# A change to a kernel

A Trainium2 kernel in Tile. Each change is traced through the code before it is run; then its result is given, and at the end why.

## The inputs

From the reference program:

~~~python
D_MODEL = 1024
BATCH = 1
SEQ = 1024
DEPTH = 1
N_MIXERS = 2
N_FNET_LAYERS = (DEPTH + N_MIXERS - 1) // N_MIXERS
N_SSD_LAYERS = DEPTH // N_MIXERS
LN_EPS = 1e-5
DEEPNORM_ALPHA = (2.0 * DEPTH) ** 0.25
DEEPNORM_BETA = (8.0 * DEPTH) ** -0.25
FN_WIDTH = D_MODEL
FN_GROUPS = 8
FN_GROUP_DIM = FN_WIDTH // FN_GROUPS
SSM_EXPAND = 2
D_INNER = SSM_EXPAND * D_MODEL
HEAD_DIM = 64
N_SSM_HEADS = D_INNER // HEAD_DIM
SSM_GROUPS = 8
HEADS_PER_GROUP = N_SSM_HEADS // SSM_GROUPS
D_STATE = 128
SSM_CONV = 5
CHUNK = 128
CONV_DIM = D_INNER + 2 * SSM_GROUPS * D_STATE
D_IN_PROJ = D_INNER + CONV_DIM + 2 * N_SSM_HEADS
D_FF = 2816
FF_CONV = 3
kernel_name = "bidir_fnet_ssd_hybrid_deepnorm"
~~~

The reference program's inputs, by name, type and shape:

~~~text
x: float32 [1, 1024, 1024]
emb_ln_g: float32 [1024]
emb_ln_b: float32 [1024]
fn_w_in: float32 [1, 1024, 1024]
fn_b_in: float32 [1, 1024]
fn_w_out: float32 [1, 1024, 1024]
fn_b_out: float32 [1, 1024]
ssd_w_in: float32 [0, 1024, 6208]
ssd_conv_w: float32 [0, 5, 4096]
ssd_conv_b: float32 [0, 4096]
ssd_a_log_fwd: float32 [0, 32]
ssd_a_log_bwd: float32 [0, 32]
ssd_dt_bias_fwd: float32 [0, 32]
ssd_dt_bias_bwd: float32 [0, 32]
ssd_d: float32 [0, 32]
ssd_norm_g: float32 [0, 2048]
ssd_w_out: float32 [0, 2048, 1024]
ln_tok_g: float32 [1, 1024]
ln_tok_b: float32 [1, 1024]
ff_w_up: float32 [1, 1024, 5632]
ff_conv_w: float32 [1, 3, 5632]
ff_conv_b: float32 [1, 5632]
ff_w_down: float32 [1, 2816, 1024]
ln_ffn_g: float32 [1, 1024]
ln_ffn_b: float32 [1, 1024]
~~~

## The kernel

This version passes the check below.

~~~python
import math
from contextlib import ExitStack
import numpy as np
import concourse.bass as bass
import concourse.tile as tile
from concourse import mybir
from concourse._compat import with_exitstack
F32 = mybir.dt.float32
F32R = mybir.dt.float32r
AF = mybir.ActivationFunctionType
ALU = mybir.AluOpType
P = 128
SEQ = 1024
D = 1024
KT = D // P
G = 8
GD = 128
DFF = 2816
NF = DFF // P
HALF = 512
NFREQ = 514
EPS = 1e-5
ALPHA = 2.0 ** 0.25
def parts(v):
    w = np.ascontiguousarray(v, np.float64).astype(np.float32)
    u = w.view(np.uint32).astype(np.uint64)
    u = (u + 0x7FF + ((u >> 12) & 1)) & 0xFFFFF000
    hi = u.astype(np.uint32).view(np.float32)
    return hi, (np.asarray(v, np.float64) - hi).astype(np.float32)
def constants():
    j = np.arange(1, 64)
    d = np.arange(GD)
    s = 1.0 / math.sqrt(GD)
    ang = 2.0 * np.pi * ((d[:, None] * j[None, :]) % GD) / GD
    ctab = np.concatenate(
        [np.cos(ang), np.ones((GD, 1)), np.where(d % 2 == 0, 1.0, -1.0)[:, None], np.sin(ang)], axis=1
    ) * s
    n = np.arange(HALF)
    k = np.arange(HALF + 1)
    a2 = 2.0 * np.pi * ((n[:, None] * k[None, :]) % SEQ) / SEQ
    cc = np.zeros((HALF, NFREQ))
    cc[:, : HALF + 1] = np.cos(a2) / 32.0
    ss = np.sin(a2[:, :HALF]) / 32.0
    ss[:, 0] = 0.0
    ss[0] = 0.0
    alt = np.zeros((P, NFREQ))
    alt[0, : HALF + 1] = np.where(k % 2 == 0, -1.0, 1.0) / 32.0
    for r in (32, 64, 96):
        alt[r] = alt[0]
    dlt = np.zeros((40, 2))
    dlt[:8, 0] = 32.0
    dlt[32:40, 0] = 32.0
    msk = np.zeros((8, 520))
    for g in range(8):
        msk[g, 2 * g : 2 * g + 2] = 1.0
        msk[g, 16 + 63 * g : 16 + 63 * (g + 1)] = 1.0
    m0 = np.ones((P, 1))
    m0[0] = 0.0
    small = np.concatenate([ctab, np.eye(P), m0, np.full((P, 2), -0.5)], axis=1)
    f = np.float32
    return {
        "c_small": small.astype(f),
        "c_cos": np.stack([v.reshape(4, P, NFREQ) for v in parts(cc)], axis=2),
        "c_sin": np.stack([v.reshape(4, P, HALF) for v in parts(ss)], axis=2),
        "c_alt": alt.astype(f),
        "c_dlt": dlt.astype(f),
        "c_msk": msk.astype(f),
    }
def row_order():
    t = np.arange(HALF)
    r = (SEQ - t) % SEQ
    r[0] = HALF
    return np.concatenate([t, r])
def layout(inp):
    a = {}
    a["x"] = inp["x"][0][row_order()].reshape(8, P, D)
    a["winT"] = inp["fn_w_in"][0].T.reshape(G, GD, D)
    wo = inp["fn_w_out"][0].reshape(G, GD, D)
    a["w1"] = wo[:, 1:64].reshape(4, 126, D)
    a["w2"] = wo[:, :64:-1].reshape(4, 126, D)
    e = wo[:, 0:65:64].reshape(16, D)
    we = np.zeros((80, D), e.dtype)
    for r in (0, 32, 64):
        we[r : r + 16] = e
    a["we"] = we
    up = inp["ff_w_up"][0].reshape(2, KT // 2, P, 2, NF, P)
    a["wup"] = up.transpose(4, 3, 2, 0, 1, 5).reshape(NF, 2, P, D)
    a["wd"] = inp["ff_w_down"][0].reshape(NF, P, D)
    cw = np.concatenate([inp["ff_conv_w"][0], inp["ff_conv_b"][0][None]], axis=0).reshape(4, 2, NF, P)
    a["cols"] = np.concatenate(
        [
            inp["emb_ln_g"].reshape(KT, P).T,
            inp["fn_b_in"][0].reshape(G, P).T,
            inp["ln_tok_g"][0].reshape(KT, P).T,
            inp["ln_tok_b"][0].reshape(KT, P).T,
            cw.transpose(3, 2, 1, 0).reshape(P, NF * 8),
        ],
        axis=1,
    )
    a["rows"] = np.stack(
        [
            inp["emb_ln_g"],
            inp["emb_ln_b"],
            inp["fn_b_out"][0],
            inp["ln_tok_g"][0],
            inp["ln_tok_b"][0],
            inp["ln_ffn_g"][0],
            inp["ln_ffn_b"][0],
        ]
    ).reshape(7, 1, D)
    a.update(constants())
    return {k: np.ascontiguousarray(v) for k, v in a.items()}
@with_exitstack
def encoder_layer(ctx: ExitStack, tc: tile.TileContext, a, out: bass.AP):
    nc = tc.nc
    cpool = ctx.enter_context(tc.tile_pool(name="cpool", bufs=1))
    pool = ctx.enter_context(tc.tile_pool(name="pool", bufs=1))
    ps = ctx.enter_context(tc.tile_pool(name="ps", bufs=8, space=bass.MemoryType.PSUM))
    dram = ctx.enter_context(tc.tile_pool(name="dram", bufs=1, space=bass.MemoryType.DRAM))
    N4, N2 = 46, 7
    def t4(shape, dt, name):
        return pool.tile(shape, dt, name=name, tag="t4", bufs=N4)
    def t2(shape, dt, name):
        return pool.tile(shape, dt, name=name, tag="t2", bufs=N2)
    def st(shape, dt, name):
        return pool.tile(shape, dt, name=name, tag="small", bufs=24)
    def bank(name):
        return ps.tile([P, 512], F32, name=name, tag="bank")
    def raw(ap):
        return ap.bitcast(F32)
    def flat(ap):
        return ap.rearrange("p a b -> p (a b)")
    def lows(lo, src, hi, eng=nc.vector):
        eng.tensor_tensor(out=lo, in0=src, in1=raw(hi), op=ALU.subtract)
    def split(hi, lo, src, eng=nc.vector):
        nc.scalar.copy(out=hi, in_=src)
        lows(lo, src, hi, eng)
    def mm3(outs, lh, ll, rh, rl, first, last, **kw):
        n = len(outs)
        for i in range(n):
            nc.tensor.matmul(outs[i], ll, rh[i], start=first, stop=False, **kw)
        for i in range(n):
            nc.tensor.matmul(outs[i], lh, rl[i], start=False, stop=False, **kw)
        for i in range(n):
            nc.tensor.matmul(outs[i], lh, rh[i], start=False, stop=last, **kw)
    hs = (slice(0, 512), slice(512, 1024))
    small = cpool.tile([P, 2 * P + 3], F32, name="small")
    nc.sync.dma_start(out=small, in_=a["c_small"])
    dft = small[:, 0:P]
    ident = small[:, P : 2 * P]
    m0 = small[:, 2 * P : 2 * P + 1]
    mhalf = small[:, 2 * P + 1 : 2 * P + 3]
    cols = cpool.tile([P, 32 + NF * 8], F32, name="cols")
    nc.sync.dma_start(out=cols, in_=a["cols"])
    def row(i, name):
        t = t4([P, D], F32, name)
        nc.sync.dma_start(out=t, in_=a["rows"][i].broadcast_to([P, D]))
        return t
    def stats(x, name, out):
        bs = st([P, 2, 6], F32, name + "bs")
        for h in range(2):
            nc.vector.bn_stats(out=bs[:, h], in_=x[:, hs[h]])
        nc.vector.bn_aggr(out=out, in_=bs)
    def rstd(mv, name):
        n = mv.shape[1]
        v = st([P, n], F32, name + "v")
        rs = st([P, n], F32, name + "rs")
        nc.vector.tensor_scalar(out=v, in0=mv[:, :, 1], scalar1=EPS, scalar2=None, op0=ALU.add)
        nc.gpsimd.tensor_tensor(out=rs, in0=v, in1=mhalf[:, 0:n], op=ALU.pow)
        return rs
    def center(x, mv, rs, q):
        nc.vector.tensor_scalar(
            out=x, in0=x, scalar1=mv[:, q, 0:1], scalar2=rs[:, q : q + 1], op0=ALU.subtract, op1=ALU.mult
        )
    xt = [None] * 8
    def load_x(i):
        xt[i] = t4([P, D], F32, f"x{i}")
        nc.sync.dma_start(out=xt[i], in_=a["x"][i])
    winT = []
    def load_win(g):
        t = t4([P, D], F32, f"winT{g}")
        nc.sync.dma_start(out=t, in_=a["winT"][g])
        winT.append(t)
    for g in range(4):
        load_win(g)
    load_x(0)
    load_x(4)
    for g in range(4, 8):
        load_win(g)
    load_x(1)
    load_x(5)
    embb = row(1, "embb")
    for i in range(2, 4):
        load_x(i)
        load_x(4 + i)
    eo = [None] * 4
    hT = [None] * 4
    gT = [None] * 4
    mvs = [None] * 8
    def pair_stats(t):
        mv = st([P, 2, 2], F32, f"mv{t}")
        for q in range(2):
            stats(xt[t + 4 * q], f"x{t}{q}", mv[:, q])
        mvs[t] = mv, rstd(mv, f"x{t}")
    def pair_center(t):
        f, r = xt[t], xt[4 + t]
        center(f, *mvs[t], 0)
        center(r, *mvs[t], 1)
        e = t4([P, D], F32, f"e{t}")
        o = t4([P, D], F32, f"o{t}")
        if t == 0:
            nc.vector.scalar_tensor_tensor(out=e, in0=r, scalar=m0, in1=f, op0=ALU.mult, op1=ALU.add)
            nc.vector.scalar_tensor_tensor(out=o, in0=f, scalar=m0, in1=r, op0=ALU.mult, op1=ALU.subtract)
        else:
            nc.vector.tensor_tensor(out=e, in0=f, in1=r, op=ALU.add)
            nc.gpsimd.tensor_tensor(out=o, in0=f, in1=r, op=ALU.subtract)
        eo[t] = (e, o)
        hT[t] = [[t4([P, KT, P], F32R, f"hT{t}{z}{l}") for l in range(2)] for z in range(2)]
    def turn(t, z):
        for q in range(2):
            b = bank(f"tr{t}{z}{q}")
            for i in range(4):
                c0 = (q * 4 + i) * P
                nc.tensor.transpose(out=b[:, i * P : (i + 1) * P], in_=eo[t][z][:, c0 : c0 + P], identity=ident)
            k = slice(4 * q, 4 * q + 4)
            split(flat(hT[t][z][0][:, k]), flat(hT[t][z][1][:, k]), b)
    def residual(t):
        for i in (t, 4 + t):
            nc.vector.tensor_tensor(out=xt[i], in0=xt[i], in1=embg, op=ALU.mult)
            nc.gpsimd.tensor_tensor(out=xt[i], in0=xt[i], in1=bout, op=ALU.add)
    wph = [t4([P, D], F32R, f"wph{kt}") for kt in range(KT)]
    wpl = [t4([P, D], F32R, f"wpl{kt}") for kt in range(KT)]
    wps = {}
    def project(kt, g):
        if g % 4 == 0:
            wps[kt] = bank(f"wps{g}{kt}")
        q = g % 4
        nc.tensor.matmul(
            wps[kt][:, q * P : (q + 1) * P], winT[g][:, kt * P : (kt + 1) * P], dft, start=True, stop=True
        )
    def project_done(kt, half, via_pool):
        b, c, sc = wps[kt], hs[half], cols[:, kt : kt + 1]
        nc.scalar.activation(out=wph[kt][:, c], in_=b, func=AF.Identity, scale=sc)
        if via_pool:
            v = t2([P, 512], F32, f"wpv{kt}")
            nc.scalar.activation(out=v, in_=b, func=AF.Identity, scale=sc)
            nc.gpsimd.tensor_tensor(out=wpl[kt][:, c], in0=v, in1=raw(wph[kt][:, c]), op=ALU.subtract)
        else:
            nc.vector.scalar_tensor_tensor(
                out=wpl[kt][:, c], in0=b, scalar=sc, in1=raw(wph[kt][:, c]), op0=ALU.mult, op1=ALU.subtract
            )
    def groups_of(w):
        return w.rearrange("p (g c) -> p g c", c=P)
    def spread(dst, src, q):
        m = slice(16 + 252 * q, 16 + 252 * (q + 1))
        e = slice(8 * q, 8 * q + 8)
        return (
            (dst[:, m].rearrange("p (g c) -> p g c", c=63), src[:, :, 0:63]),
            (dst[:, e].rearrange("p (g c) -> p g c", c=2), src[:, :, 63:65]),
        )
    def even_part(b):
        return b[:, 0:264].rearrange("p (g c) -> p g c", c=66)
    def mix_even(t):
        g = [t4([P, 2, 520], F32R, f"ge{t}"), t4([P, 2, 504], F32R, f"go{t}")]
        gT[t] = g
        be = [bank(f"be{t}{q}") for q in range(2)]
        he, hl = hT[t][0]
        for kt in range(KT):
            mm3(
                [even_part(x) for x in be],
                he[:, kt],
                hl[:, kt],
                [groups_of(wph[kt])[:, 4 * q : 4 * q + 4, 0:66] for q in range(2)],
                [groups_of(wpl[kt])[:, 4 * q : 4 * q + 4, 0:66] for q in range(2)],
                kt == 0,
                kt == KT - 1,
            )
        def done():
            for q in range(2):
                src = even_part(be[q])
                for hi, sr in spread(g[0][:, 0], src, q):
                    nc.scalar.copy(out=hi, in_=sr)
                for (hi, sr), (lo, _) in zip(spread(g[0][:, 0], src, q), spread(g[0][:, 1], src, q)):
                    lows(lo, sr, hi)
        return done
    def mix_odd(t):
        g = gT[t][1]
        bo = bank(f"bo{t}")
        ho, hl = hT[t][1]
        b3 = bo.rearrange("p (g c) -> p g c", c=64)
        for kt in range(KT):
            mm3(
                [b3],
                ho[:, kt],
                hl[:, kt],
                [groups_of(wph[kt])[:, :, 64:128]],
                [groups_of(wpl[kt])[:, :, 64:128]],
                kt == 0,
                kt == KT - 1,
            )
        def done():
            g3 = [g[:, l].rearrange("p (g c) -> p g c", c=63) for l in range(2)]
            split(g3[0], g3[1], b3[:, :, 1:64])
        return done
    hx = t2([P, KT, 65], F32R, "hx")
    ex = t2([P, 520], F32R, "ex")
    nc.gpsimd.memset(raw(hx), 0.0)
    nc.gpsimd.memset(raw(ex), 0.0)
    def mid_row():
        bx = [bank(f"bx{q}") for q in range(2)]
        for kt in range(KT):
            for l, w in enumerate((wph[kt], wpl[kt])):
                for q in range(2):
                    nc.tensor.matmul(
                        even_part(bx[q])[0:65],
                        hx[:, kt],
                        groups_of(w)[:, 4 * q : 4 * q + 4, 0:66],
                        start=kt == 0 and l == 0,
                        stop=kt == KT - 1 and l == 1,
                    )
        return bx
    def mid_done(bx):
        for r0 in (0, 64):
            for q in range(2):
                src = even_part(bx[q])[r0 : r0 + 1]
                for (hi, sr), (lo, _) in zip(
                    spread(ex[r0 : r0 + 1], src, q), spread(ex[r0 + 32 : r0 + 33], src, q)
                ):
                    split(hi, lo, sr)
    bT = cpool.tile([P, G], F32, name="bT")
    def bias_mul(g):
        nc.gpsimd.tensor_tensor(out=winT[g], in0=winT[g], in1=embb, op=ALU.mult)
    def bias_sum(g):
        nc.scalar.activation(out=winT[g], in_=winT[g], func=AF.Identity, accum_out=bT[:, g : g + 1])
    b8 = t2([40, 520], F32R, "b8")
    def bias_block():
        nc.vector.tensor_tensor(out=bT, in0=bT, in1=cols[:, 8:16], op=ALU.add)
        bb = bank("bb")
        nc.tensor.matmul(bb[:8, :P], bT, dft, start=True, stop=True)
        bs8 = t2([8, P], F32, "bs8")
        nc.scalar.copy(out=bs8, in_=bb[:8, :P])
        msk = t2([8, 520], F32, "msk")
        nc.sync.dma_start(out=msk, in_=a["c_msk"])
        nc.gpsimd.memset(raw(b8), 0.0)
        b8f = t2([8, 520], F32, "b8f")
        for w0, cw, s0 in ((0, 2, 63), (16, 63, 0)):
            m = slice(w0, w0 + 8 * cw)
            nc.vector.tensor_tensor(
                out=b8f[:, m].rearrange("p (g c) -> p g c", c=cw),
                in0=msk[:, m].rearrange("p (g c) -> p g c", c=cw),
                in1=bs8[:, s0 : s0 + cw].unsqueeze(1).broadcast_to([8, 8, cw]),
                op=ALU.mult,
            )
        nc.scalar.copy(out=b8[0:8], in_=b8f)
        lows(b8[32:40], b8f, b8[0:8])
    def table(name, src, n):
        tiles = []
        for t in range(4):
            tt = t4([P, 2, n], F32R, f"{name}{t}")
            nc.gpsimd.dma_start(out=tt, in_=src[t])
            tiles.append(tt)
        return tiles
    for g in range(4):
        for kt in range(KT):
            project(kt, g)
    pair_stats(0)
    for kt in range(KT):
        project_done(kt, 0, kt > 2)
    pair_center(0)
    for g in range(4, 7):
        for kt in range(4):
            project(kt, g)
    pair_stats(1)
    turn(0, 0)
    for kt in range(4):
        project(kt, 7)
    for kt in range(4):
        project_done(kt, 1, False)
    turn(0, 1)
    for kt in range(4, 8):
        for g in range(4, 8):
            project(kt, g)
        project_done(kt, 1, False)
    for g in range(2):
        bias_mul(g)
    pair_center(1)
    for l in range(2):
        nc.scalar.copy(out=hx[:, :, 64 * l : 64 * l + 1], in_=raw(hT[0][1][l][:, :, 0:1]))
    for t in range(4):
        de = mix_even(t)
        if t < 2:
            pair_stats(t + 2)
            for g in range(4 * t + 2, min(4 * t + 6, 8)):
                bias_mul(g)
        if t < 3:
            turn(t + 1, 0)
        de()
        if t < 2:
            pair_center(t + 2)
        do = mix_odd(t)
        if t < 3:
            turn(t + 1, 1)
        do()
        if t < 2:
            for g in range(4 * t, 4 * t + 4):
                bias_sum(g)
        if t == 0:
            embg = row(0, "embg")
            bout = row(2, "bout")
        if t == 1:
            alt = t2([P, NFREQ], F32R, "alt")
            nc.gpsimd.dma_start(out=alt, in_=a["c_alt"])
            dlt = cpool.tile([40, 2], F32R, name="dlt")
            nc.gpsimd.dma_start(out=dlt, in_=a["c_dlt"])
            ctab = table("ct", a["c_cos"], NFREQ)
            nc.scalar.mul(embg, embg, ALPHA)
            nc.vector.scalar_tensor_tensor(out=bout, in0=embb, scalar=ALPHA, in1=bout, op0=ALU.mult, op1=ALU.add)
        if t == 2:
            bx0 = mid_row()
            bias_block()
            mid_done(bx0)
            pte = t2([80, NFREQ], F32R, "pte")
            nc.gpsimd.memset(raw(pte), 0.0)
        if t in (1, 2):
            residual(t - 1)
    wee_f = t4([80, D], F32, "wee_f")
    nc.sync.dma_start(out=wee_f, in_=a["we"])
    wee = t4([80, D], F32R, "wee")
    folds, we, wo = [], [], []
    def fold_load(j):
        ta = t4([126, D], F32, f"w1_{j}")
        tb = t4([126, D], F32, f"w2_{j}")
        nc.sync.dma_start(out=ta, in_=a["w1"][j])
        nc.sync.dma_start(out=tb, in_=a["w2"][j])
        folds.append((ta, tb, t4([126, D], F32, f"wd_{j}")))
    def fold_sums(j):
        ta, tb, td = folds[j]
        nc.vector.tensor_tensor(out=td, in0=ta, in1=tb, op=ALU.subtract)
        nc.gpsimd.tensor_tensor(out=ta, in0=ta, in1=tb, op=ALU.add)
    def fold_split(j, lst, src):
        w = [t4([126, D], F32R, f"wf{len(we)}{len(wo)}{l}") for l in range(2)]
        split(w[0], w[1], src)
        lst.append(w)
    blocks = [slice(0, 128)] + [slice(16 + 126 * j, 142 + 126 * j) for j in range(4)]
    cs = (slice(0, 258), slice(258, 514))
    pt, qt = [], []
    def dft_cos(bi):
        sl = blocks[bi]
        m = sl.stop - sl.start
        bp = [bank(f"bp{bi}{q}") for q in range(2)]
        o2 = [bp[0][:m, 0:258], bp[1][:m, 0:256]]
        for t in range(4):
            ge = gT[t][0]
            mm3(
                o2,
                ge[:, 0, sl],
                ge[:, 1, sl],
                [ctab[t][:, 0, c] for c in cs],
                [ctab[t][:, 1, c] for c in cs],
                t == 0,
                False,
            )
        nc.tensor.matmul(bp[0][:m, 0:2], b8[:, sl], dlt, start=False, stop=False)
        for q in range(2):
            nc.tensor.matmul(o2[q], ex[:, sl], alt[:, cs[q]], start=False, stop=True)
        if bi == 0:
            w = pte
            for q in range(2):
                s16 = o2[q][0:16]
                nc.scalar.copy(out=w[0:16, cs[q]], in_=s16)
                lows(w[32:48, cs[q]], s16, w[0:16, cs[q]])
                nc.scalar.copy(out=w[64:80, cs[q]], in_=s16)
        else:
            w = t4([126, 2, NFREQ], F32R, f"pt{bi}")
            for q in range(2):
                split(w[:, 0, cs[q]], w[:, 1, cs[q]], o2[q])
        pt.append(w)
    def dft_sin(j):
        sl = slice(126 * j, 126 * (j + 1))
        bq = bank(f"bq{j}")
        for t in range(4):
            g = gT[t][1]
            mm3([bq[:126]], g[:, 0, sl], g[:, 1, sl], [stab[t][:, 0]], [stab[t][:, 1]], t == 0, t == 3)
        w = t4([126, 2, HALF], F32R, f"qt{j}")
        split(w[:, 0], w[:, 1], bq[:126])
        qt.append(w)
    for j in range(4):
        fold_load(j)
    stab = table("sn", a["c_sin"], HALF)
    for bi in range(5):
        dft_cos(bi)
        if bi == 0:
            nc.scalar.copy(out=wee, in_=wee_f)
        if bi < 4:
            fold_sums(bi)
        if bi:
            fold_split(bi - 1, wo, folds[bi - 1][2])
        if bi == 1:
            nc.vector.tensor_tensor(out=wee[64:80], in0=wee_f[64:80], in1=raw(wee[64:80]), op=ALU.subtract)
    q5 = t2([126, 5, 65], F32R, "q5")
    nc.gpsimd.memset(raw(q5), 0.0)
    for j in range(4):
        for l in range(2):
            nc.scalar.copy(out=q5[:, j, 64 * l : 64 * l + 1], in_=raw(pt[j + 1][:, l, HALF : HALF + 1]))
    nc.scalar.copy(out=q5[0:80, 4, 0:1], in_=raw(pt[0][:, HALF : HALF + 1]))
    for j in range(4):
        dft_sin(j)
        fold_split(j, we, folds[j][0])
        if j < 2:
            residual(j + 2)
    h1d = dram.tile([8, P, D], F32, name="h1d")
    vt = [[[t4([P, 2, 512], F32, f"v{q}{k2}{s}") for s in range(2)] for k2 in range(2)] for q in range(2)]
    def mid_out():
        b5 = [bank(f"b5{h}") for h in range(2)]
        for j in range(4):
            for l in range(2):
                for h in range(2):
                    nc.tensor.matmul(b5[h][0:65], q5[:, j], we[j][l][:, hs[h]], start=j == 0 and l == 0, stop=False)
        for h in range(2):
            nc.tensor.matmul(b5[h][0:65], q5[0:80, 4], wee[:, hs[h]], start=False, stop=True)
            z = xt[4][0:1, hs[h]]
            for r0 in (0, 64):
                nc.vector.tensor_tensor(out=z, in0=b5[h][r0 : r0 + 1], in1=z, op=ALU.add)
    def out_sin(t):
        kc = slice(t * P, (t + 1) * P)
        bv = [bank(f"bv{t}{h}") for h in range(2)]
        for j in range(4):
            mm3(
                bv,
                qt[j][:, 0, kc],
                qt[j][:, 1, kc],
                [wo[j][0][:, c] for c in hs],
                [wo[j][1][:, c] for c in hs],
                j == 0,
                j == 3,
            )
        for h in range(2):
            q = t2([P, 512], F32, f"q{t}{h}")
            nc.scalar.copy(out=q, in_=bv[h])
            f, r = xt[t][:, hs[h]], xt[4 + t][:, hs[h]]
            nc.gpsimd.tensor_tensor(out=f, in0=f, in1=q, op=ALU.subtract)
            nc.gpsimd.tensor_tensor(out=r, in0=r, in1=q, op=ALU.add)
    bws = {}
    def out_cos(t, part):
        kc = slice(t * P, (t + 1) * P)
        if part == 0:
            bws[t] = [bank(f"bw{t}{h}") for h in range(2)]
            for h in range(2):
                nc.tensor.matmul(bws[t][h], pt[0][:, kc], wee[:, hs[h]], start=True, stop=False)
        for j in (0, 1) if part == 0 else (2, 3):
            mm3(
                bws[t],
                pt[j + 1][:, 0, kc],
                pt[j + 1][:, 1, kc],
                [we[j][0][:, c] for c in hs],
                [we[j][1][:, c] for c in hs],
                False,
                j == 3,
            )
    def out_ln(t):
        mv = [st([P, 1, 2], F32, f"zmv{t}{q}") for q in range(2)]
        ids = (t, 4 + t)
        def adds(q):
            for h in range(2):
                z = xt[ids[q]][:, hs[h]]
                if ids[q] == 4:
                    nc.vector.scalar_tensor_tensor(out=z, in0=bws[t][h], scalar=m0, in1=z, op0=ALU.mult, op1=ALU.add)
                else:
                    nc.vector.tensor_tensor(out=z, in0=z, in1=bws[t][h], op=ALU.add)
        def finish(q, rs):
            center(xt[ids[q]], mv[q], rs, 0)
            nc.sync.dma_start(out=h1d[ids[q]], in_=xt[ids[q]])
        adds(0)
        stats(xt[ids[0]], f"z{t}0", mv[0][:, 0])
        rs0 = rstd(mv[0], f"z{t}0")
        adds(1)
        finish(0, rs0)
        stats(xt[ids[1]], f"z{t}1", mv[1][:, 0])
        finish(1, rstd(mv[1], f"z{t}1"))
    def out_turn(t, s, both=False):
        c = slice(t * P, (t + 1) * P)
        for q in range(2):
            b = bank(f"tt{t}{s}{q}")
            for u in range(4):
                c0 = (q * 4 + u) * P
                nc.tensor.transpose(
                    out=b[:, u * P : (u + 1) * P], in_=xt[4 * s + t][:, c0 : c0 + P], identity=ident
                )
            for u in range(4):
                k = 4 * q + u
                dst = vt[q][u // 2][s][:, u % 2, c]
                src = b[:, u * P : (u + 1) * P]
                g, be = cols[:, 16 + k : 17 + k], cols[:, 24 + k : 25 + k]
                if both and q == 1:
                    nc.vector.tensor_scalar(out=dst, in0=src, scalar1=g, scalar2=be, op0=ALU.mult, op1=ALU.add)
                else:
                    nc.scalar.activation(out=dst, in_=src, func=AF.Identity, scale=g, bias=be)
    raws, sums, ast, bst = {}, {}, {}, {}
    def load_up(j):
        raws[j] = []
        for v in range(2):
            w = t4([P, D], F32, f"wr{j}{v}")
            nc.sync.dma_start(out=w, in_=a["wup"][j, v])
            raws[j].append(w)
    def sub(o, x, y):
        nc.gpsimd.tensor_tensor(out=o, in0=x, in1=y, op=ALU.subtract)
    def prep_sums(j):
        w1, w2 = raws[j]
        s1, s2, s3, s4 = [t2([P, 512], F32, f"s{i}_{j}") for i in range(4)]
        nc.gpsimd.tensor_tensor(out=s1, in0=w2[:, 0:512], in1=w2[:, 512:], op=ALU.add)
        sub(s2, s1, w1[:, 0:512])
        sub(s3, w1[:, 0:512], w2[:, 0:512])
        sub(s4, w1[:, 512:], s2)
        sums[j] = {
            1: w1[:, 0:512],
            2: w1[:, 512:],
            3: s4,
            4: w2[:, 512:],
            5: s1,
            6: s2,
            7: s3,
        }
    def prep(j, which):
        for i in which:
            t = t4([P, 2, 4, P], F32R, f"a{i}_{j}")
            split(flat(t[:, 0]), flat(t[:, 1]), sums[j][i])
            ast[j, i] = t
    v11, v12 = [[vt[0][k2][s] for k2 in range(2)] for s in range(2)]
    v21, v22 = [[vt[1][k2][s] for k2 in range(2)] for s in range(2)]
    ca, cb = slice(0, 256), slice(256, 512)
    full = slice(0, 512)
    s1v, s2v, s4v = [], [], []
    bsrc = {1: v11, 2: v21, 3: v22, 4: s4v, 5: s1v, 6: s2v, 7: v12}
    def prep_b(i, c, eng=nc.vector):
        if i not in bst:
            bst[i] = [[t4([P, 2, 512], F32R, f"b{i}{k2}{l}") for l in range(2)] for k2 in range(2)]
        for k2 in range(2):
            hi, lo = bst[i][k2]
            split(hi[:, :, c], lo[:, :, c], bsrc[i][k2][:, :, c], eng)
    def bsums(t, eng, n=1):
        c = slice(t * P, (t + n) * P)
        if t == 0:
            s1v.extend(t4([P, 2, 512], F32, f"s1v{k2}") for k2 in range(2))
            s2v.extend(t4([P, 2, 512], F32, f"s2v{k2}") for k2 in range(2))
        for k2 in range(2):
            for o, x, y in ((s1v, v12, v11), (s2v, v22, s1v), (v12, v22, v12)):
                eng.tensor_tensor(out=o[k2][:, :, c], in0=x[k2][:, :, c], in1=y[k2][:, :, c], op=ALU.subtract)
    def prod(j, i, b, first, last, c=full):
        t = ast[j, i]
        for kt in range(4):
            rh, rl = bst[i][kt // 2]
            mm3(
                [b[:, c]],
                t[:, 0, kt],
                t[:, 1, kt],
                [rh[:, kt % 2, c]],
                [rl[:, kt % 2, c]],
                first and kt == 0,
                last and kt == 3,
                skip_group_check=not first,
            )
    bx, by, bz, cc = {}, {}, {}, {}
    def add(o, b, x):
        nc.vector.tensor_tensor(out=o, in0=b, in1=x, op=ALU.add)
    def first_two(j):
        if j > 1:
            bx[j] = bank(f"bx{j}")
            prod(j, 1, bx[j], True, True)
            cc[j] = [t4([P, SEQ], F32, f"c{j}{v}") for v in range(2)]
            nc.scalar.copy(out=cc[j][0][:, 0:512], in_=bx[j])
        by[j] = bank(f"by{j}")
        prod(j, 6, by[j], True, True)
    def u2(j):
        c = cc[j][0]
        add(c[:, 512:], by[j], c[:, 0:512])
    load_up(0)
    out_sin(0)
    prep_sums(0)
    mid_out()
    out_cos(0, 0)
    out_cos(0, 1)
    out_ln(0)
    for t in range(1, 4):
        out_sin(t)
        out_cos(t, 0)
        if t == 3:
            prep(0, (1, 2))
            prep_b(1, ca)
            prep_b(2, ca)
            prep_b(5, ca)
            prep(0, (5, 6))
        for s in range(2):
            out_turn(t - 1, s)
        out_cos(t, 1)
        out_ln(t)
        if t < 3:
            bsums(t - 1, nc.vector)
    load_up(1)
    bx[0], by[0], bz[0], bx[1] = [bank(n) for n in ("bx0", "by0", "bz0", "bx1")]
    cc[0] = [t4([P, SEQ], F32, f"c0{v}") for v in range(2)]
    prod(0, 1, bx[0], True, True, ca)
    nc.scalar.copy(out=cc[0][0][:, ca], in_=bx[0][:, ca])
    prod(0, 5, bz[0], True, True, ca)
    prod(0, 2, bx[0], False, True, ca)
    prep_b(6, ca, nc.gpsimd)
    prep_sums(1)
    out_turn(3, 0, True)
    prep_b(1, cb)
    prep_b(2, cb, nc.gpsimd)
    prep(1, (1,))
    prod(0, 6, by[0], True, True, ca)
    out_turn(3, 1, True)
    bsums(2, nc.vector, 2)
    prod(0, 1, bx[0], False, True, cb)
    nc.scalar.copy(out=cc[0][0][:, cb], in_=bx[0][:, cb])
    prep_b(5, cb)
    prep_b(6, cb)
    prod(0, 2, bx[0], False, True, cb)
    prod(1, 1, bx[1], True, True)
    cc[1] = [t4([P, SEQ], F32, f"c1{v}") for v in range(2)]
    prep(1, (2,))
    prep(0, (7,))
    prep_b(7, full)
    nc.scalar.copy(out=cc[1][0][:, 0:512], in_=bx[1])
    prod(0, 5, bz[0], False, True, cb)
    prod(0, 6, by[0], False, True, cb)
    prod(1, 2, bx[1], False, True)
    u2(0)
    for k2 in range(2):
        t = t4([P, 2, 512], F32, f"s4v{k2}")
        nc.gpsimd.tensor_tensor(out=flat(t), in0=flat(v21[k2]), in1=flat(s2v[k2]), op=ALU.subtract)
        s4v.append(t)
    prep(1, (6,))
    prep(0, (4, 3))
    prep_b(4, full, nc.gpsimd)
    prep_b(3, full, nc.gpsimd)
    gd = dram.tile([NF, P, SEQ], F32, name="gd")
    def tap(t, c, w, lo, hi, sh, wi):
        nc.vector.scalar_tensor_tensor(
            out=t[:, lo:hi],
            in0=c[:, lo + sh : hi + sh],
            scalar=w[:, wi : wi + 1],
            in1=t[:, lo:hi],
            op0=ALU.mult,
            op1=ALU.add,
        )
    spill, ct = {}, {}
    def store(j):
        nc.scalar.dma_start(out=gd[j], in_=spill.pop(j))
    def conv_taps(j, v):
        c = cc[j][v]
        t = t4([P, SEQ], F32, f"t{j}{v}")
        w0 = 32 + 8 * j + 4 * v
        w = cols[:, w0 : w0 + 4]
        nc.scalar.activation(out=t, in_=c, func=AF.Identity, scale=w[:, 1:2], bias=w[:, 3:4])
        tap(t, c, w, 1, 513, -1, 0)
        tap(t, c, w, 0, 512, 1, 2)
        tap(t, c, w, 513, 1023, 1, 0)
        tap(t, c, w, 514, 1024, -1, 2)
        tap(t, c, w, 512, 513, 511, 2)
        tap(t, c, w, 1023, 1024, -511, 0)
        ct[j, v] = t
    def conv_done(j):
        tg, tv = ct.pop((j, 0)), ct.pop((j, 1))
        nc.scalar.activation(out=tg, in_=tg, func=AF.Silu)
        nc.gpsimd.tensor_tensor(out=tg, in0=tg, in1=tv, op=ALU.mult)
        spill[j] = tg
    groups = [range(0, 3), range(3, 6)] + [range(k, k + 4) for k in range(6, NF, 4)]
    down_in = {}
    def load_down_raw(k):
        gr = t4([P, SEQ], F32, f"gr{k}")
        nc.sync.dma_start(out=gr, in_=gd[k])
        wr = t4([P, D], F32, f"wdr{k}")
        nc.sync.dma_start(out=wr, in_=a["wd"][k])
        return gr, wr
    def load_down_g(k):
        gr, wr = down_in[k] = down_in.get(k) or load_down_raw(k)
        g = [t4([P, SEQ], F32R, f"g{k}{l}") for l in range(2)]
        split(g[0], g[1], gr)
        return g
    def load_down_w(k):
        wr = down_in.pop(k)[1]
        w = [t4([P, D], F32R, f"wd{k}{l}") for l in range(2)]
        split(w[0], w[1], wr)
        return w
    def load_down(k):
        return load_down_g(k), load_down_w(k)
    for j in range(NF):
        if j + 2 < NF:
            load_up(j + 2)
        elif j + 2 == NF:
            down_in[0] = load_down_raw(0)
        else:
            for k in (1, 2):
                down_in[k] = load_down_raw(k)
        if j:
            bz[j] = bank(f"bz{j}")
            prod(j, 5, bz[j], True, True)
            if j > 1:
                prod(j, 2, bx[j], False, True)
        prod(j, 7, by[j], False, True)
        cg, cv = cc[j]
        if j == NF - 1:
            g0 = load_down_g(0)
        add(cv[:, 512:], by[j], cg[:, 0:512])
        add(cv[:, 512:], bz[j], cv[:, 512:])
        if j == NF - 1:
            nxt = [(g0, load_down_w(0))]
            conv_taps(j - 1, 1)
            conv_done(j - 1)
            tokg, tokb = row(3, "tokg"), row(4, "tokb")
        if j + 1 < NF:
            first_two(j + 1)
            prep(j + 1, (5, 2, 7) if j else (5, 7))
        prod(j, 4, by[j], False, True)
        add(cv[:, 0:512], by[j], cg[:, 0:512])
        nc.scalar.copy(out=cg[:, 0:512], in_=bx[j])
        if j:
            store(j - 1)
        prod(j, 3, bz[j], False, True)
        add(cg[:, 512:], bz[j], cg[:, 512:])
        if j + 1 < NF:
            u2(j + 1)
            if j + 2 < NF:
                prep_sums(j + 2)
                prep(j + 2, (1, 6))
            prep(j + 1, (4, 3))
        conv_taps(j, 0)
        if j != NF - 2:
            if j == NF - 1:
                nxt += [load_down(1), load_down(2)]
                nc.scalar.mul(tokg, tokg, ALPHA)
                nc.scalar.mul(tokb, tokb, ALPHA)
            conv_taps(j, 1)
            conv_done(j)
    store(NF - 1)
    acc = []
    def load_acc(i):
        z = t4([P, D], F32, f"acc{i}")
        nc.sync.dma_start(out=z, in_=h1d[i])
        acc.append(z)
    def residual2(i):
        for eng, c in ((nc.vector, slice(0, 384)), (nc.gpsimd, slice(384, 1024))):
            eng.tensor_tensor(out=acc[i][:, c], in0=acc[i][:, c], in1=tokg[:, c], op=ALU.mult)
            eng.tensor_tensor(out=acc[i][:, c], in0=acc[i][:, c], in1=tokb[:, c], op=ALU.add)
    for i in range(8):
        load_acc(i)
    residual2(0)
    fin = {}
    def down_mm(b, rc, hh, ks, first, last):
        for q, (g, w) in enumerate(ks):
            mm3(
                [b[h] for h in hh],
                g[0][:, rc],
                g[1][:, rc],
                [w[0][:, hs[h]] for h in hh],
                [w[1][:, hs[h]] for h in hh],
                first and q == 0,
                last and q == len(ks) - 1,
            )
    def finish(i):
        mv, rs = fin.pop(i)
        rc = slice(i * P, (i + 1) * P)
        z = acc[i]
        nb = st([P, 1], F32, f"nb{i}")
        nc.vector.scalar_tensor_tensor(
            out=nb, in0=mv[:, 0, 0:1], scalar=-1.0, in1=rs, op0=ALU.mult, op1=ALU.mult
        )
        if i < 7:
            nc.scalar.activation(out=z, in_=z, func=AF.Identity, scale=rs, bias=nb)
            nc.vector.tensor_tensor(out=z, in0=z, in1=ffg, op=ALU.mult)
            nc.gpsimd.tensor_tensor(out=z, in0=z, in1=ffb, op=ALU.add)
            nc.sync.dma_start(out=out[rc], in_=z)
            return
        c, d = slice(0, 640), slice(640, 1024)
        nc.scalar.activation(out=z[:, d], in_=z[:, d], func=AF.Identity, scale=rs, bias=nb)
        center(z[:, c], mv, rs, 0)
        for eng, e in ((nc.vector, c), (nc.gpsimd, d)):
            eng.tensor_tensor(out=z[:, e], in0=z[:, e], in1=ffg[:, e], op=ALU.mult)
            eng.tensor_tensor(out=z[:, e], in0=z[:, e], in1=ffb[:, e], op=ALU.add)
            nc.sync.dma_start(out=out[rc, e], in_=z[:, e])
    for gi, grp in enumerate(groups):
        cur, nxt = nxt, []
        last = gi == len(groups) - 1
        if gi == 1:
            ffg, ffb = row(5, "ffg"), row(6, "ffb")
        bs = {}
        if gi == 0:
            for q in range(len(cur)):
                for i in range(4):
                    if q == 0:
                        bs[i] = [bank(f"dn0{i}{h}") for h in range(2)]
                    rc = slice(i * P, (i + 1) * P)
                    down_mm(bs[i], rc, (0, 1), cur[q : q + 1], q == 0, q == len(cur) - 1)
        for i in range(8):
            rc = slice(i * P, (i + 1) * P)
            if i in bs:
                b = bs[i]
            else:
                b = [bank(f"dn{gi}{i}{h}") for h in range(2)]
                for hh in ((0,), (1,)) if last and i == 7 else ((0, 1),):
                    down_mm(b, rc, hh, cur, True, True)
            if not last and i % 2 == 0 and i // 2 < len(groups[gi + 1]):
                nxt.append(load_down(groups[gi + 1][i // 2]))
            if gi == 0 and i < 7:
                residual2(i + 1)
            s6 = st([P, 2, 6], F32, f"obs{i}")
            for h in range(2):
                z = acc[i][:, hs[h]]
                nc.vector.tensor_tensor(out=z, in0=z, in1=b[h], op=ALU.add)
                if last:
                    nc.vector.bn_stats(out=s6[:, h], in_=z)
            if last:
                mv = st([P, 1, 2], F32, f"omv{i}")
                nc.vector.bn_aggr(out=mv[:, 0], in_=s6)
                fin[i] = mv, rstd(mv, f"o{i}")
                if i:
                    finish(i - 1)
                if i == 7:
                    finish(7)
def kernel(**inputs):
    from concourse import bacc
    from concourse.bass_utils import run_bass_kernel_spmd
    nc = bacc.Bacc("TRN2", target_bir_lowering=False, num_devices=1)
    arrays = layout({k: np.asarray(v) for k, v in inputs.items()})
    aps = {}
    for name, v in arrays.items():
        aps[name] = nc.dram_tensor(name, v.shape, mybir.dt.from_np(v.dtype), kind="ExternalInput").ap()
    out = nc.dram_tensor("out", (SEQ, D), F32, kind="ExternalOutput").ap()
    with tile.TileContext(nc) as tc:
        et = mybir.EngineType
        with tc.manual_schedule(engines={et.PE, et.DVE, et.Activation, et.Pool}):
            encoder_layer(tc, aps, out)
    res = run_bass_kernel_spmd(nc, [arrays], core_ids=[0])
    y = np.empty((1, SEQ, D), np.float32)
    y[0, row_order()] = res.results[0]["out"]
    return y
~~~

## The check

Each version is built for the chip and then run in the instruction-level simulator with its race detector on. The run must end, and the outputs must be finite and agree with the reference within bounds. A version can fail by a data race, a semaphore race, a deadlock, NaN or inf, wrong values, a read of memory that it has not written, or a refusal by the build. The simulator fills memory that was never written with NaN and refuses most reads of bytes that still belong to an earlier tile. Tile gives a tile its slot at its first write; tiles of one tag take their slots in the order in which the code first writes them, while other ready work may be reordered; a deadlock over slots is found when the kernel is built. The race detector takes semaphore waits and drains, with what follows from them, as order. Queue order serves between TensorE's matmuls and transposes, except in the row-tile case below; on another engine it does not order a compute instruction's write after an earlier compute instruction's read, whatever the distance. It also counts as data races, when nothing orders them, two engines on one PSUM bank and 32-partition quadrant, reads included; two matmuls from different row tiles of one tiling mode into one bank and quadrant; and two Pool instructions in which different Q7 cores both read or both write the same 16 partitions, the cores being counted from each operand's start partition. A wait on an engine's compute instruction covers its earlier compute instructions. Most reads of SBUF or PSUM bytes last written under another tensor's name are refused, padding included.

## Change 1, to the kernel above

~~~diff
--- before.py
+++ after.py
@@ -805,17 +805,17 @@
         add(cv[:, 512:], by[j], cg[:, 0:512])
         add(cv[:, 512:], bz[j], cv[:, 512:])
         if j == NF - 1:
-            nxt = [(g0, load_down_w(0))]
+            nxt = [(g0, load_down_w(0)), load_down(1)]
             conv_taps(j - 1, 1)
-            conv_done(j - 1)
             tokg, tokb = row(3, "tokg"), row(4, "tokb")
+            by[j] = bank(f"by{j}x")
         if j + 1 < NF:
             first_two(j + 1)
             prep(j + 1, (5, 2, 7) if j else (5, 7))
         prod(j, 4, by[j], False, True)
         add(cv[:, 0:512], by[j], cg[:, 0:512])
         nc.scalar.copy(out=cg[:, 0:512], in_=bx[j])
-        if j:
+        if 0 < j < NF - 1:
             store(j - 1)
         prod(j, 3, bz[j], False, True)
         add(cg[:, 512:], bz[j], cg[:, 512:])
@@ -825,12 +825,14 @@
                 prep_sums(j + 2)
                 prep(j + 2, (1, 6))
             prep(j + 1, (4, 3))
+        if j == NF - 1:
+            nxt.append(load_down(2))
+            conv_done(j - 1)
+            store(j - 1)
+            nc.scalar.mul(tokg, tokg, ALPHA)
+            nc.scalar.mul(tokb, tokb, ALPHA)
         conv_taps(j, 0)
         if j != NF - 2:
-            if j == NF - 1:
-                nxt += [load_down(1), load_down(2)]
-                nc.scalar.mul(tokg, tokg, ALPHA)
-                nc.scalar.mul(tokb, tokb, ALPHA)
             conv_taps(j, 1)
             conv_done(j)
     store(NF - 1)
@@ -900,7 +902,7 @@
                 b = [bank(f"dn{gi}{i}{h}") for h in range(2)]
                 for hh in ((0,), (1,)) if last and i == 7 else ((0, 1),):
                     down_mm(b, rc, hh, cur, True, True)
-            if not last and i % 2 == 0 and i // 2 < len(groups[gi + 1]):
+            if gi and not last and i % 2 == 0 and i // 2 < len(groups[gi + 1]):
                 nxt.append(load_down(groups[gi + 1][i // 2]))
             if gi == 0 and i < 7:
                 residual2(i + 1)
@@ -918,6 +920,8 @@
                     finish(i - 1)
                 if i == 7:
                     finish(7)
+            if gi == 0 and i % 2 == 0 and i // 2 < len(groups[gi + 1]):
+                nxt.append(load_down(groups[gi + 1][i // 2]))
 def kernel(**inputs):
     from concourse import bacc
     from concourse.bass_utils import run_bass_kernel_spmd
~~~

### Trace

1. The diff, hunk by hunk.
 - Hunk 1a, at `j == NF - 1` (j = 21): `load_down(1)` moves up beside `load_down_w(0)`. Tag "t4", tiles g10, g11, wd10, wd11.
 - Hunk 1b: `conv_done(j - 1)` leaves this place, while `conv_taps(j - 1, 1)` stays.
 - Hunk 1c: `by[j] = bank(f"by{j}x")` gives `by[21]` a new PSUM tile, tag "bank", 8 slots of 2 KiB per partition.
 - Hunk 1d: `if j: store(j - 1)` becomes `if 0 < j < NF - 1`, so j = 21 skips it there.
 - Hunk 2: after the `prod(j, 3, ...)` part, j = 21 runs `load_down(2)`, `conv_done(20)`, `store(20)` and the two scalings of tokg and tokb. The old copies between the two `conv_taps` calls go.
 - Hunks 3 and 4: in down group 0, the loads for group 1 move from before `residual2` to the end of the row-tile body. Other groups keep their place.

2. Hunk 1a, slots. Does loading k = 1 earlier exhaust the 46 t4 slots, or wait for a release that comes later on the same engine? Live tiles entering j = 21:
 - bst sets 2, 3, 4, 5, 7 at four tiles each, 20 (sets 1 and 6 were last used in `first_two(21)` during j = 20);
 - ast[21] for 5, 2, 7, 4, 3, making 5;
 - c21's first half tile, c20's v tile and t200, 3;
 - gr0 and wdr0, 2.
 The total is 30. The raws for k = 1, 2 add 4, giving 34. Even with no release by the prods, g0 (2), cv21 (1), wd0 (2) and g1 with wd1 (4) reach 43, t201 makes 44, and tokg and tokb make 46. Products 5, 2 and 7 of j = 21 stand earlier in code order and free 3 ast tiles and 12 bst tiles, and the splits free the raws. No slot has to wait on a later instruction.

3. Hunk 1a, indices. `down_in[1]` and `down_in[2]` are filled at the top of j = 21 by `for k in (1, 2)`. `load_down_g(1)` fetches the pair and `load_down_w(1)` pops it. The DRAM rows gd[1] and gd[2] were stored at j = 2 and j = 3. `nxt` becomes [0, 1] here and then receives 2, which are the three entries that `groups[0] = range(0, 3)` needs. Closed.

4. Hunks 1b, 1d and 2: is `spill[20]` present when it is stored? At j = 20, `conv_taps(20, 0)` ran and set `ct[20, 0]`; the `j != NF - 2` test skipped the rest. At j = 21, `conv_taps(20, 1)` sets `ct[20, 1]`, then `conv_done(20)` pops both and writes `spill[20]`, and `store(20)` pops it. Had the old `if j: store(j - 1)` remained it would have met a missing key; the new condition excludes j = 21. For j = 1..20, `store(j - 1)` remains. `conv_done(21)` and `store(21)` follow. Every key is written before it is popped.

5. Tokg and tokb: `row(3)` and `row(4)` start their DMAs before the two `nc.scalar.mul`, in place on SBUF, and `residual2(0)` comes after. The operands are unchanged. Closed.

6. Hunk 1c. First the passing order on `by[j]`: `first_two(j)` runs `prod(j, 6, by[j], True, True)`, which starts the bank. `prod(j, 7, by[j], False, True)` adds. `add(cv[:, 512:], by[j], cg[:, 0:512])` reads products 6 + 7 plus product 1. Then `prod(j, 4, by[j], False, True)` adds product 4 and `add(cv[:, 0:512], by[j], cg[:, 0:512])` needs 1 + 6 + 7 + 4.

7. With the change at j = 21, the name by21 still takes products 6 and 7 and the first add reads it correctly. Then `by[j]` is rebound to by21x. `first_two(22)` is guarded by `if j + 1 < NF`, so nothing writes by21x with a start. Its first instruction is the first matmul of `prod(21, 4, by[21], False, True)`. In `prod`, `first and kt == 0` is False, so `mm3` passes `start=first` as False; every one of its 12 matmuls is non-starting.

8. Could a group check refuse it? `skip_group_check=not first` is True here, so that check is turned off for these matmuls. The same form is used for every continuing product, so no refusal follows from these lines.

9. What does the non-starting matmul do in that bank? The Trainium skill's PSUM page states that a matmul without the first flag adds where the written bit is set and overwrites where it is clear, and that the bits belong to the physical bank. All eight banks have by now been covered by 512-column, 128-partition products or transposes: bx, by and bz tiles from j = 0 to 20 rotate through them with starting products over `c=full`. Their bits are set over the full width. The matmul therefore adds onto whatever the previous tile left there, which means it reads bytes last written under another tile's name.

10. Is there a case that escapes? The legal neighbour is `prod(0, 1, bx[0], False, True, cb)`: there an earlier starting matmul on the same tile, columns ca, cleared the bits of the whole bank, so columns cb are overwritten. By21x has no such start. If the slot chosen happened to be by21's own bank, products 6 + 7 would be there and the sum would be numerically right, but the bytes still belong to the name by21. With any other bank, stale values come in and products 6 + 7 are lost. Neither case makes the access legal.

11. If the accumulate were not counted as a read, the second add would give `cv[:, 0:512]` = stale + product 4 + product 1, unless the bank is by21's own. That half feeds `conv_taps(21, 1)`, the gate product and gd[21], so 128 of 2816 hidden channels over half the rows would be wrong. The values would be finite.

12. Slots of the PSUM tag: bx21, bz21 and by21x are live, while by21 is released after its last reader, the first add. Eight slots suffice, and no wait cycle forms.

13. Hunks 3 and 4: for group 0 the loads run at i = 0, 2, 4 for k = 3, 4, 5. The guard `gi and` prevents double loading. Peak t4: cur 12, nxt 12, acc 8, tokg and tokb 2, raws at most 2, giving 36. Banks: the four pairs allocated for i = 0..3 fill all 8, and the bank pair of i = 4 waits for the adds of i = 0 on VectorE, which precede the later work. The moved splits sit after those adds and feed only group 1. Closed.

14. Weighing. The moved loads, stores and scalings close. The one certain fault is by21x: its first matmul accumulates with set bits on bytes of an earlier tile. With written bits followed and foreign bytes refused, that read is met first, before the wrong sum can reach the output. The forecast is a refused read of another tile's data; wrong values are the alternative if the accumulate is not checked as a read.

Verdict before the run: it reads memory that it has not written, or goes out of bounds (chance of passing: 3 in 100).

### Result

The version read memory that it had not written, or went out of bounds.

~~~text
RuntimeError: Attempt to read data for psum tensor by21x_5154 (id: 162) accessed memory that's potentially conflicting with
  - bx19_4702 (line 128, id: 153)
~~~

## Trying a fix

Steps 7 and 9 found it: by21x_5154 (id 162) is the rebound tile, and bx19_4702 (line 128, id 153) the earlier owner of its bank. Product 4 needs the bank holding products 6 and 7, so the rebinding must go; starting by21x would lose them.

~~~diff
--- before.py
+++ after.py
@@ -809,5 +809,4 @@
             conv_taps(j - 1, 1)
             tokg, tokb = row(3, "tokg"), row(4, "tokb")
-            by[j] = bank(f"by{j}x")
         if j + 1 < NF:
             first_two(j + 1)
~~~

Product 4 continues in by21 after the first add has read it, as for every other j, so both halves of `cv` get their terms. One PSUM tile fewer is live. The earlier loads, the later `store(20)` and the moved group 0 loads remain; the failing version already built with them, so a slot deadlock is unlikely. The residual risk is a fault past the refused read, in the down projection. Chance of passing: 94 in 100.

The patched version passed the check.

The run confirms that continuing product 4 in by21 passes the check; the patched version was not run on a chip, and no hunk was tested alone. The patch cures the fault. It gives up the separate bank, so product 4 again waits for the first add. "must go" is too strong: by21x could be started if another add took products 6 and 7 from by21 into `cv[:, 0:512]`. "One PSUM tile fewer is live" is false after that add, by step 12.

## Why change 1 failed

The deciding rule comes from the Trainium skill's PSUM page: a matmul without the first flag adds wherever the written bit of the physical bank is set. In the passing kernel the start of product 6 on the same tile protected these lines.

On a chip the same rule adds stale bx19 sums and drops products 6 and 7 from `cv[:, 0:512]`, so wrong finite values are likely with no error raised (not run).

The trace in hindsight. The forecast was right, and steps 7 and 9 decided it. Step 11 is false in "over half the rows": `tap(t, c, w, 1, 513, -1, 0)` also carries column 511 into column 512, so 513 of the 1024 columns of gd[21] would be wrong. Step 7 gives a wrong reason: `first_two(22)` would start by22 and not by21x, which goes unstarted because `first_two(21)` ran in j = 20 on the old tile. Step 9 is false for j = 0, whose starting products cover `ca` and not `full`; the bits are set over the full width all the same. Step 6 is false for j = 0 too: `first_two(0)` is never called, and `prod(0, 6, by[0], True, True, ca)` starts that bank. The message settles step 10's doubt, since the slot was bx19's and not by21's own, and step 14's doubt, since the accumulate is checked as a read. The moved loads, stores and scalings that steps 2 to 5 and 13 closed also stand in the patched version, which passed.

To carry over. When a change rebinds a PSUM accumulator to a fresh tile partway through a chain, check that the new tile's first matmul has `start` true, or that the new tile was zeroed before it and its non-starting matmuls have `skip_group_check` True as here, and that any sums in the old tile that are still needed are read from there.
